# A change to a kernel

A Trainium2 kernel in raw Bass. Each change is traced through the code before it is run; then its result is given, and at the end why.

## The inputs

From the reference program:

~~~python
D_MODEL = 1024
BATCH = 1
SEQ = 512
DEPTH = 1
NSA_HEADS = 8
NSA_KV_GROUPS = 2
NSA_HPG = NSA_HEADS // NSA_KV_GROUPS
NSA_HEAD_DIM = 64
CMP_BLOCK = 32
CMP_STRIDE = 16
CMP_HIDDEN = 256
SLC_BLOCK = 64
SLC_COUNT = 16
WINDOW = 512
Q_BLOCK = 128
ROPE_THETA = 500000.0
ROPE_DIM = NSA_HEAD_DIM // 4
RET_HEADS = 4
RET_HEAD_DIM = 128
RET_CHUNK = 128
RET_ROT_BASE = 10000.0
MLP_HIDDEN = 4 * D_MODEL
NORM_EPS = 1e-6
NEG = -1e30
BIG = 1e30
NSA_Q_W = NSA_HEADS * NSA_HEAD_DIM
NSA_KV_W = NSA_KV_GROUPS * NSA_HEAD_DIM
RET_W = RET_HEADS * RET_HEAD_DIM
IN_SIZES = (NSA_Q_W, NSA_KV_W, NSA_KV_W, NSA_KV_W, NSA_KV_W, NSA_KV_W, NSA_KV_W, 3 * NSA_HEADS,
            RET_W, RET_W, RET_W, RET_W, D_MODEL, D_MODEL)
IN_WIDTH = sum(IN_SIZES)
CHUNK = 64
HEAD_DIM = 64
FOX_HEADS = 8
DSA_HEADS = 8
IDX_HEADS = 8
IDX_DIM = 32
TOPK_MAX = 256
ROPE_FRACTION = 4
D_FF = 2816
N_SUBLAYERS = 3
FOX_WIDTH = FOX_HEADS * HEAD_DIM
DSA_WIDTH = DSA_HEADS * HEAD_DIM
D_IN = sum(IN_SIZES_2)
def setup_inputs(seed=0):
    out = dict(first_inputs(seed))
    for name, value in second_inputs(seed + 1).items():
        if name != "x":
            out[name + "_2"] = value
    return out
def setup_inputs(seed=0):
    import zlib
    import numpy as np
    out = dict(_drawn_inputs(seed))
    spreads = {}
    factors = {'norm_mix': 3.777,
     'cmp_pos_k': 8.0,
     'cmp_pos_v': 3.876,
     'norm_mlp': 3.072,
     'norm_final': 2.802,
     'ada_b_2': 3.493,
     'norm_g_2': 4.241,
     'fox_f_bias_2': 64.0,
     'fox_qk_g_2': 8.0,
     'dsa_qk_g_2': 8.0}
    for name, (base, spread) in spreads.items():
        noise = np.random.default_rng([zlib.crc32(name.encode()), seed]).standard_normal(out[name].shape)
        drawn = base * np.exp(spread * noise) if base else spread * noise
        out[name] = jnp.asarray(drawn.astype(out[name].dtype))
    for name, factor in factors.items():
        out[name] = (out[name] * factor).astype(out[name].dtype)
    return out
~~~

## The kernel

This version passes the check below. Parts that the changes do not touch are left out, as marked.

~~~python
import math
from contextlib import ExitStack
import numpy as np
import concourse.bass as bass
from concourse import mybir
F32 = mybir.dt.float32
F32R = mybir.dt.float32r
I32 = mybir.dt.int32
ALU = mybir.AluOpType
ACT = mybir.ActivationFunctionType
AX = mybir.AxisListType.X
P = 128
S = 512
NT = S // P
D = 1024
KD = D // P
# ... lines 17 to 20 left out
NEG = -1e30
# ... lines 22 to 29 left out
N_CMP = (S - 32) // 16 + 1
CMP_S = 16
C_ID, C_MEAN, C_HD128, C_HD64, C_PN, C_PR, C_PI, C_CAUSAL, C_ADM, C_CMP, C_MISC = [i * P for i in range(11)]
# ... lines 33 to 35 left out
C_END = C_EPS + 1
V_MIX, V_MLP, V_FINAL, V_G2, V_C, V_ADAB = 0, 8, 16, 24, 48, 56
V2_PEK, V2_PEV, V2_FQ, V2_FK, V2_DQ, V2_DK, V2_N = 0, 16, 32, 33, 34, 35, 36
def weight_stream():
    at, n = {}, 0
# ... lines 41 to 45 left out
        at[name] = n
# ... lines 47 to 49 left out
def proj_blocks():
    rope = lambda t, i, trig, perm, scale=1.0: ("rope", t, i, trig, perm, scale)
    nsa = [("B", W1["q"] + 128 * b, 256, True, [rope("qT", 2 * b + c, 0, C_PN, 0.125) for c in range(2)]) for b in range(2)]
# ... lines 53 to 60 left out
    fox = [("B", W2["fq"] + 256 * b, 128, False, [("norm", "fqT", 2 * b + c, 0) for c in range(2)]) for b in range(2)]
    fox += [("B", W2["fk"] + 256 * b, 128, False, [("norm", "fkT", 2 * b + c, 1) for c in range(2)]) for b in range(2)]
    fox += [("G", 48, "rowS", 2)]
    dsa = [("K", W2["dk"], 0, False, [("normrope", "dkT", 0, 3, 0, C_PN), rope("ikT", 0, 1, C_PI)])]
# ... lines 65 to 88 left out
def mix_kernel(nc, T, out):
    with ExitStack() as ctx:
# ... lines 91 to 94 left out
        def sb(name, shape, dt=F32, at=None):
            size = int(np.prod(shape[1:])) * 4
            if at is None:
                at = used[0]
                used[0] += (size + 31) // 32 * 32
                assert used[0] <= 229344, used[0]
            return nc.alloc_sbuf_tensor_at(name, list(shape), dt, offset=at)
        KB = 1024
        xT = sb("xT", [P, KD, S])
        hhi = sb("hhi", [P, KD, S], F32R)
        hlo = sb("hlo", [P, KD, S], F32R)
# ... lines 106 to 108 left out
        R = used[0]
        used[0] += 64 * KB
        hidhi = sb("hidhi", [P, 16, S], F32R, R)
        hidlo = sb("hidlo", [P, 16, S], F32R, R + 32 * KB)
        xrow = sb("xrow", [P, NT, D], F32, R + 32 * KB)
        t4 = lambda name, at, n=4, dt=F32: sb(name, [P, n, S], dt, R + at * KB)
# ... lines 115 to 123 left out
        kshift = sb("kshift", [P, 2, S], F32, R + 24 * KB)
        blkhi = sb("blkhi", [P, CMP_S, 62], F32R, R + 52 * KB)
        blklo = sb("blklo", [P, CMP_S, 62], F32R, R + 56 * KB)
        partb = sb("partb", [P, KD, S], F32, R + 44 * KB)
        mixlo1 = sb("mixlo1", [P, KD, S], F32R, R + 44 * KB)
        mixhi1 = sb("mixhi1", [P, KD, S], F32R, R)
# ... lines 130 to 138 left out
        sel = t4("sel", 52, 4, F32R)
# ... lines 140 to 142 left out
        FThl = sb("FThl", [P, S], F32R, R + 44 * KB)
# ... lines 144 to 148 left out
        mixhi2 = sb("mixhi2", [P, KD, S], F32R, R)
        O2 = {"a": (t4("foxhi", 0, 4, F32R), t4("foxlo", 8, 4, F32R)),
              "b": (t4("dsahi", 16, 4, F32R), t4("dsalo", 24, 4, F32R))}
        trig = sb("trig", [P, 2, 2, S])
        cst = sb("cst", [P, C_END])
# ... lines 154 to 158 left out
        st = sb("st", [P, 4, S])
        tmp = sb("tmp", [P, 4, S])
        rstd = sb("rstd", [P, S])
        rdiag = rstd[:, :].rearrange("p (t n) -> p t n", t=NT)
        early, root = sb("early", [P, 8]), sb("root", [P, 6, NT])
        hidrow = rstd[:, :].rearrange("p (v n) -> p v n", v=2)
        narrowT = rstd
        Pb = sb("Pb", [P, 2, S])
        posi = sb("posi", [P, S], I32, used[0])
        PT = sb("PT", [P, 2, S])
# ... lines 169 to 175 stand in the diff
        blkf = tmp[:, 2:4, :].rearrange("p a n -> p (a n)")[:, 0:CMP_S * 62].rearrange("p (s c) -> p s c", s=CMP_S)
        gsig2 = sb("gsig2", [P, 2, S], F32, used[0])
        wsm = sb("wsm", [P, KD, 48], F32, None)
        wsmhi = sb("wsmhi", [P, KD, 48], F32R)
        wsmlo = sb("wsmlo", [P, KD, 48], F32R)
        rows = Pb[:, :, :].rearrange("p a n -> p (a n)")
        P3 = [st, tmp, trig[:, :, :, :].rearrange("p a b n -> p (a b) n")]
# ... lines 183 to 187 left out
        ps = ctx.enter_context(nc.psum_tensor("ps", [P, 8, S], F32))
        col = lambda c, n=1: cst[:, c:c + n]
        ident = cst[:, C_ID:C_ID + P]
# ... lines 191 to 213 left out
        dve = sem("dve_chain")
# ... lines 215 to 224 left out
        mx_ready, ix_sel = sem("mx_ready"), sem("ix_sel")
# ... lines 226 to 230 left out
        BL = dict(zip(("nsa", "rq", "rk", "rvg", "fox", "dsa"), proj_blocks()))
# ... lines 232 to 244 left out
        for name in BL:
            p = P0[name]
            for turn in PLAN[name][1]:
                for kind, v in turn:
                    post_event[name, kind, v] = p
# ... lines 250 to 268 left out
        mm = 0
# ... lines 270 to 294 left out
        UNITS1 = [(i, cc, b) for i in range(NT) for cc in range(2) for b in range(3)]
        BLOCKS1 = [1 if b == 0 else i + 1 for i, cc, b in UNITS1]
        TURNS1 = [sum(BLOCKS1[:u]) for u in range(len(UNITS1) + 1)]
        WIDTH1 = [N_CMP if b == 0 else (i + 1) * P for i, cc, b in UNITS1]
        UNITS2 = [("fox", i, cc) for i in reversed(range(NT)) for cc in range(2)]
        UNITS2 += [("dsa", i, cc) for i in range(NT) for cc in range(2)]
        BLOCKS2 = [i + 1 for _, i, _ in UNITS2]
# ... lines 302 to 305 left out
        at_qk, at_max, at_exp, at_nrm, at_tr, at_pt, at_pv, at_hi, at_done = (
            {ph: sem(f"{ph}_{w}") for ph in ("nsa", "fd")} for w in ("qk", "max", "exp", "nrm", "tr", "pt", "pv", "hi", "done"))
        mb_g, mb_p, mb_sig, mb_m = (sem(n) for n in ("mb_g", "mb_p", "mb_sig", "mb_m"))
        ma_g, ma_p, ma_sig, ma_m, ma_t, ma_hi = (sem(n) for n in ("ma_g", "ma_p", "ma_sig", "ma_m", "ma_t", "ma_hi"))
        masks_ready = sem("masks_ready")
# ... lines 311 to 325 left out
        def _(sp):
# ... lines 327 to 363 left out
            def load_rows(name, w, k0):
                s0 = AT[name]
                K = DOWN_K[name]
# ... lines 367 to 476 left out
        def _(pe):
# ... lines 478 to 485 left out
            def turn_vectors():
# ... lines 487 to 489 left out
                pe.transpose(ps[:, 3, 0:V2_N], rows[0:V2_N, P:2 * P], cst[0:V2_N, C_ID:C_ID + V2_N]).then_inc(vec_turned, 1)
# ... lines 491 to 507 left out
            def projection(name, hn):
# ... lines 509 to 513 left out
                def bank(x):
# ... lines 515 to 519 left out
                for n in range(len(blocks) + 2):
                    if n < len(blocks):
                        b = blocks[n]
                        if b[0] == "B":
                            banks = [bank(g + c) for c in range(2)]
                            for q in range(2):
                                pe.wait_ge(w_split, s + 1)
                                hi, lo = slab(s)
                                for c in range(2):
                                    for k in range(4):
# ... lines 530 to 532 left out
                                        cc = slice(P * c, P * c + P)
# ... lines 534 to 651 left out
            def compress_out():
# ... lines 653 to 655 left out
                for kv in range(2):
                    for hc in range(2):
                        at = (2 * kv + hc) * 64
                        mm = pe.transpose(ps[:, 7, at:at + 62], hidrow[0:62, kv, P * hc:P * hc + P], cst[0:62, C_ID:C_ID + 62])
                mm.then_inc(cm_turn, 1)
                pe.wait_ge(cm_hidT, 1)
                for kv in range(2):
                    for g in range(2):
                        gs = slice(64 * g, 64 * g + 64)
                        for hc in range(2):
                            hid = hidc[:, kv, hc, N_CMP * g:N_CMP * (g + 1)]
                            if kv == 0:
                                mm = pe.matmul(ps[gs, 7, 0:N_CMP], cmpw2[:, 0, hc, :], hid, start=hc == 0, stop=hc == 1)
                            else:
                                mm = pe.matmul(ps[0:N_CMP, 7, 128 + 64 * g:192 + 64 * g], hid, cmpw2[:, 1, hc, :],
# ... lines 671 to 680 left out
            def index_unit(u):
# ... lines 682 to 685 left out
                for a, h in enumerate(heads):
# ... lines 687 to 713 left out
            def nsa_attention():
                def score_pair(u, p):
                    i, cc, b = UNITS1[u]
                    n, x = WIDTH1[u], 4 * u + 2 * p
                    if x >= 2:
                        pe.wait_ge(at_exp["nsa"], x - 1)
                    for g in range(2):
# ... lines 721 to 732 stand in the diff
                        pe.wait_ge(at_nrm["nsa"], u + 1)
                    if t >= 2:
                        pe.wait_ge(at_pt["nsa"], t - 1)
                    for p in range(2):
                        for g in range(2):
                            mm = pe.transpose(ps[0:nk, 3 + t % 2, (2 * g + p) * P:(2 * g + p + 1) * P],
                                              P3[u % 3][:, 2 * p + g, j * P:j * P + nk], ident)
                    mm.then_inc(at_tr["nsa"], 1)
                def values(u, j):
                    i, cc, b = UNITS1[u]
                    t, nk = TURNS1[u] + j, min(P, WIDTH1[u])
                    if u % 6 == 0 and u > 0:
                        pe.wait_ge(at_done["nsa"], u // 6)
                    pe.wait_ge(at_pt["nsa"], t + 1)
                    for g in range(2):
                        v = vcmp[0:N_CMP, 64 * g:64 * g + 64] if b == 0 else \
                            vrow[:, j, 128 * (b - 1) + 64 * g:128 * (b - 1) + 64 * g + 64]
                        mm = pe.matmul(ps[64 * g:64 * g + 64, 5, 256 * cc:256 * cc + 256], v,
                                       SQ[t % 4][0:nk, 256 * g:256 * g + 256], start=b == 0,
                                       stop=b == 2 and j == BLOCKS1[u] - 1)
                    mm.then_inc(at_pv["nsa"], 1)
                def branch_b(d, k0, k1):
                    branch("mixb1", d, k0, k1, O1["b"], (rt_done, 4))
                n = len(UNITS1)
# ... lines 757 to 808 left out
            def forget_keys():
                pe.wait_ge(pj_ev, GEND["dsa"])
                pe.wait_ge(pj_dve, PEND["dsa"])
                pe.wait_ge(f_scan, 1)
                pe.matmul(ps[:, 5, :], twice[:, :], FT, start=True, stop=True).then_inc(f_copied, 1)
            def fd_attention():
                def score_pair(u, p):
                    kind, i, cc = UNITS2[u]
                    n, c, x = (i + 1) * P, 2 * cc + p, 4 * u + 2 * p
                    if x >= 2:
                        pe.wait_ge(at_exp["fd"], x - 1)
# ... lines 820 to 840 stand in the diff
                        pe.wait_ge(at_nrm["fd"], u + 1)
                    if t >= 2:
                        pe.wait_ge(at_pt["fd"], t - 1)
                    for p in range(2):
                        for g in range(2):
                            mm = pe.transpose(ps[:, 3 + t % 2, (2 * g + p) * P:(2 * g + p + 1) * P],
                                              P3[u % 3][:, 2 * p + g, j * P:j * P + P], ident)
                    mm.then_inc(at_tr["fd"], 1)
                def values(u, j):
                    kind, i, cc = UNITS2[u]
                    t = TURNS2[u] + j
                    if u % 2 == 0 and u > 0 and j == 0:
                        pe.wait_ge(at_done["fd"], u // 2)
                    pe.wait_ge(at_pt["fd"], t + 1)
                    if kind == "fox":
                        for p in range(2):
                            for g in range(2):
                                c = 2 * cc + p
# ... lines 859 to 862 left out
                    else:
                        for g in range(2):
                            mm = pe.matmul(ps[64 * g:64 * g + 64, 5, 256 * cc:256 * cc + 256], dvrow[:, j, :],
                                           SQ[t % 4][:, 256 * g:256 * g + 256], start=j == 0, stop=j == i)
                    mm.then_inc(at_pv["fd"], 1)
                def filler(r, a, b):
                    for q in range(4 * FILL2[r] + a, 4 * FILL2[r] + b):
                        branch("mixa2", q // 4, q % 4, q % 4 + 1, O2["a"], (at_done["fd"], NT))
                n = len(UNITS2)
                for r in range(n + 2):
                    nb = BLOCKS2[r - 2] if r >= 2 else 0
# ... lines 874 to 1011 left out
            projection("nsa", 0)
            projection("rq", 0)
            compress_hidden(0)
            projection("rk", 0)
            compress_hidden(1)
            projection("rvg", 0)
# ... lines 1018 to 1024 stand in the diff
            nsa_attention()
            mix_last("mixa1", O1["a"], (at_done["nsa"], NT))
            down("out1", mixhi1, mixlo1, mx_ready, 0,
                 lambda m: pe.wait_ge(ma_m if m < 2 else ma_sig, 8) if m in (0, 1, 6, 7) else None)
            norm(1)
            up(0)
            down("down0", hidhi, hidlo, up_ready, 0, lambda m: pe.wait_ge(up_relu, 12 + m + 1) if m < 4 else pe.wait_ge(mod_summed, 2))
# ... lines 1032 to 1039 left out
            projection("fox", 3)
            projection("dsa", 3)
            forget_keys()
            fd_attention()
            mix_last("mixb2", O2["b"], (at_done["fd"], 2 * NT))
# ... lines 1045 to 1056 left out
        def _(sc):
# ... lines 1058 to 1081 left out
            def norm(n, late=None):
                if n == 0:
                    sc.wait_ge(ld_misc, 16)
                    sc.activation(early[:, 0:1], col(C_EPS), ACT.Sqrt)
# ... lines 1086 to 1092 left out
                    sc.activation(root[:, 0, :], early[:, 1:1 + NT], ACT.Sqrt, bias=col(C_EPS), scale=1.0 / D).then_inc(n_root, 1)
# ... lines 1094 to 1101 left out
                else:
# ... lines 1103 to 1111 left out
                    sc.activation(root[:, n, :], ps[:, 0, 0:NT], ACT.Sqrt, bias=col(C_EPS)).then_inc(n_root, 1)
# ... lines 1113 to 1121 left out
            def projection(name, hooks={}):
# ... lines 1123 to 1126 left out
                for n in range(len(BL[name]) + 2):
                    if n in hooks:
                        hooks[n]()
                    if n < len(BL[name]):
                        b = BL[name][n]
                        if b[0] == "K":
                            sc.wait_ge(pj_ev, GEND["fox"])
                            sc.activation(ikrow.rearrange("p t (a d) -> p t a d", a=4),
                                          rowS[:, :, 8:40].unsqueeze(2).broadcast_to([P, NT, 4, 32]), ACT.Copy)
                            for t in range(NT):
                                sc.wait_ge(*OUT_DONE[g])
                                sc.activation(dvrow[:, t, :], ps[:, g % 4, 64:128], ACT.Copy)
                                sc.activation(dkrow[:, t, :].rearrange("p (a d) -> p a d", a=2),
                                              ps[:, g % 4, 0:64].unsqueeze(1).broadcast_to([P, 2, 64]), ACT.Copy)\
                                  .then_inc(pj_ev, 1)
                                g += 1
                        for c in (b[4] if b[0] in "BK" else ()):
# ... lines 1144 to 1153 left out
                            else:
                                if SLOT_FREE[name, v]:
                                    sc.wait_ge(pj_dve, SLOT_FREE[name, v])
                                scale = c[5] if c[0] == "rope" else 1.0
                                a = sc.activation(st[:, v % 4, :], o, ACT.Copy, scale=scale)
# ... lines 1159 to 1183 left out
                    for kind, _ in turns[n]:
                        if kind == "ms":
                            sc.wait_ge(pj_post, p + 1)
                            sc.activation(SQ[root % 4], ps[:, 4 + p % 4, :], ACT.Sqrt, bias=col(C_EPS)).then_inc(pj_root, 1)
# ... lines 1188 to 1196 left out
            def retention():
                for h in range(4):
# ... lines 1199 to 1204 left out
                    sc.activation(PT[:, h % 2, :], ps[:, 5 + h % 2, :], ACT.Sqrt, bias=col(C_EPS)).then_inc(rt_root, 1)
                    if h >= 1:
                        retention_high(h - 1)
            def shift_dmas(kv):
                for g in range(2):
                    src = kvT[64 * g:64 * g + 64, kv, :]
                    sc.dma_start(kshift[0:64, g, :], src).then_inc(cm_shift, 16)
                    sc.dma_start(kshift[64:128, g, 0:S - 1], src[:, 1:S]).then_inc(cm_shift, 16)
            def nsa_attention():
                def exponentials(u, p):
                    for g in range(2):
                        h = 2 * p + g
                        x = 4 * u + h
# ... lines 1218 to 1224 stand in the diff
                    sc.wait_ge(at_tr["nsa"], t + 1)
                    if t >= 4:
                        sc.wait_ge(at_pv["nsa"], t - 3)
                    sc.activation(SQ[t % 4][0:nk, :], ps[0:nk, 3 + t % 2, :], ACT.Copy).then_inc(at_pt["nsa"], 1)
                def outputs(i):
                    sc.wait_ge(at_pv["nsa"], TURNS1[6 * i + 6])
                    sc.activation(O1["a"][0][:, :, i * P:(i + 1) * P], ps[:, 5, :].rearrange("p (c n) -> p c n", c=4),
                                  ACT.Copy).then_inc(at_hi["nsa"], 1)
                n = len(UNITS1)
                for r in range(n + 2):
# ... lines 1235 to 1245 left out
                    if r < n:
                        if r % 2:
                            high(AT["mixb1"] + r // 2 + SLOTS)
                        if r % 6 in (2, 3):
# ... lines 1250 to 1253 left out
                            sc.activation(gsig[:, c, :], ps[:, 6 + c, :], ACT.Tanh, scale=0.5).then_inc(mb_sig, 1)
# ... lines 1255 to 1268 left out
            def fd_attention():
                def exponentials(u, p):
                    n = BLOCKS2[u] * P
                    for g in range(2):
                        h = 2 * p + g
                        x = 4 * u + h
# ... lines 1275 to 1281 stand in the diff
                    sc.wait_ge(at_tr["fd"], t + 1)
                    if t >= 4:
                        sc.wait_ge(at_pv["fd"], t - 3)
                    sc.activation(SQ[t % 4], ps[:, 3 + t % 2, :], ACT.Copy).then_inc(at_pt["fd"], 1)
                def outputs(o):
                    i = 3 - o if o < 4 else o - 4
                    sc.wait_ge(at_pv["fd"], TURNS2[2 * o + 2])
                    sc.activation(O2["ab"[o // 4]][0][:, :, i * P:(i + 1) * P], ps[:, 5, :].rearrange("p (c n) -> p c n", c=4),
                                  ACT.Copy).then_inc(at_hi["fd"], 1)
                def index_relu(u):
# ... lines 1292 to 1296 left out
                    sc.activation(rel[u % 2][:, :, 0:w], ps[:, 6:8, 0:w], ACT.Relu, scale=32 ** -0.5).then_inc(ix_relu, 1)
                def filled(r):
                    for d in range(FILL2[r], FILL2[r + 1]):
# ... lines 1300 to 1302 left out
                        if step == 1:
# ... lines 1304 to 1306 left out
                            sc.activation(gsig2[:, c, :], ps[:, 6 + c, :], ACT.Tanh, scale=0.5).then_inc(mb_sig, 1)
                n = len(UNITS2)
                for r in range(n + 2):
                    nb = BLOCKS2[r - 2] if r >= 2 else 0
# ... lines 1311 to 1326 left out
            def forget():
                z, e = score[0:8, 0, :], score[0:8, 1, :]
                sc.wait_ge(pj_ev, GEND["fox"])
                sc.activation(z, narrowT[0:8, :], ACT.Identity, bias=foxb[:, 0:1]).then_inc(f_z, 1)
                sc.wait_ge(f_e, 1)
                sc.activation(e, e, ACT.Exp, scale=-1.0).then_inc(f_l, 1)
                sc.wait_ge(f_e, 2)
                sc.activation(e, e, ACT.Ln).then_inc(f_l, 1)
            def forget_keys():
                sc.wait_ge(f_copied, 1)
                sc.activation(FThl[:, :], ps[:, 5, :], ACT.Copy).then_inc(f_hi, 1)
# ... lines 1338 to 1360 left out
            def ffn_up(f, h):
                u0 = 22 * f + 12 * h
                def chunks(i, units=(0, 0)):
                    at = lambda c, k: i * 2 + (u0 + c + k)
# ... lines 1365 to 1374 left out
                    for c in range(2):
                        sc.wait_ge(ff_m2, at(c, 1))
# ... lines 1377 to 1389 left out
            def small_weights(count, parts):
                for lo, src in parts:
                    sc.dma_start(wsm[:, :, lo:lo + src.shape[2]], src).then_inc(ld_wsm, 16)
            sc.dma_start(cst[:, 0:C_HD128], T["consts"][:, 0:C_HD128]).then_inc(ld_cst, 16)
            for t in range(NT):
                sc.dma_start(xrow[:, t, :], T["x"][0, t * P:(t + 1) * P, :]).then_inc(ld_x[t], 16)
            with nc.allow_non_contiguous_dma(reason="9 narrow columns"):
                sc.dma_start(cst[:, C_MISC:C_END], T["consts"][:, C_MISC:C_END]).then_inc(ld_misc, 16)
            vectors = [(V_MIX, T["norm_mix"][0]), (V_MLP, T["norm_mlp"][0]), (V_FINAL, T["norm_final"]),
                       (V_G2, T["norm_g_2"][0].rearrange("s d -> (s d)")), (V_C, T["c_2"][0]), (V_ADAB, T["ada_b_2"][0])]
            for at, v in vectors:
                n = v.shape[0] // P
                sc.dma_start(rows[at:at + n, 0:P], v.rearrange("(r p) -> r p", p=P)).then_inc(ld_rows, 16)
            for at, v in ((V2_PEK, T["cmp_pos_k"][0]), (V2_PEV, T["cmp_pos_v"][0])):
                sc.dma_start(rows[at:at + CMP_S, P:2 * P], v.rearrange("(s l) d -> s (l d)", l=2)).then_inc(ld_rows, 16)
            for at, v in ((V2_FQ, T["fox_qk_g_2"][0]), (V2_DQ, T["dsa_qk_g_2"][0])):
                for half in range(2):
                    sc.dma_start(rows[at:at + 2, P + 64 * half:P + 64 * half + 64], v).then_inc(ld_rows, 16)
            sc.dma_start(foxb[:, :], T["fox_f_bias_2"][0].rearrange("(h a) -> h a", a=1)).then_inc(ld_rows, 16)
            sc.dma_start(posi[:, :], T["positions"].broadcast_to([P, S])).then_inc(ld_pos, 16)
            sc.dma_start(cst[:, C_HD128:C_MISC], T["consts"][:, C_HD128:C_MISC]).then_inc(ld_rest, 16)
# ... lines 1411 to 1437 left out
            sc.wait_ge(pj_dve, PEND["nsa"])
            sc.wait_ge(pj_ev, GEND["nsa"])
# ... lines 1440 to 1454 left out
            sc.wait_ge(pj_ev, GEND["nsa"])
# ... lines 1456 to 1469 left out
            sc.dma_start(posi[:, :], T["positions_2"].broadcast_to([P, S])).then_inc(ld_pos, 16)
# ... lines 1471 to 1493 left out
        def _(v_):
            ve = v_
            chain = [0]
            def link(ins):
                chain[0] += 1
                ins.then_inc(dve, 1)
# ... lines 1500 to 1504 left out
            def norm(n):
                a, b, q = tmp[:, 0, :], tmp[:, 1, :], SQUARES
                for x, (out_, in0, in1, square, add) in enumerate(((a, q[2], q[3], 4, 0), (b, q[4], q[5], 6, 0),
                                                                   (a, a, q[6], 7, 1), (b, b, q[7], 8, 2), (a, a, b, 8, 4)) if n else ()):
                    ve.wait_ge(n_sq, 8 * (n - 1) + square)
                    if add:
                        ve.wait_ge(n_add, 5 * (n - 1) + add)
                    ve.tensor_tensor(out_, in0, in1, ALU.add).then_inc(n_add, 1)
# ... lines 1513 to 1567 left out
            def projection(name, table_base, hooks={}):
# ... lines 1569 to 1572 left out
                for n in range(len(BL[name]) + 2):
# ... lines 1574 to 1585 left out
                    for kind, v in turns[n]:
                        c = chunks[v]
                        if kind == "ms":
# ... lines 1589 to 1596 left out
                        else:
# ... lines 1598 to 1606 left out
                            ve.tensor_tensor(BUF[c[1]][:, c[2], :], tmp[:, 0, :], tmp[:, 1, :], ALU.add)\
                              .then_inc(pj_dve, 1)
                        p += 1
            def retention():
# ... lines 1611 to 1616 left out
                for h in range(4):
                    for j in range(NT):
                        n = S - j * P
# ... lines 1620 to 1627 left out
            def compress_blocks(kv):
# ... lines 1629 to 1632 left out
                for g in range(2):
                    v = kshift[:, g, :].rearrange("p (c t) -> p t c", t=16)
                    for a in range(2):
                        last = ve.tensor_tensor(
                            blkf[:, 8 * a:8 * a + 8, N_CMP * g:N_CMP * (g + 1)], v[:, 0:16:2, a:a + N_CMP],
                            vec2[:, pe_col + 8 * a:pe_col + 8 * a + 8].unsqueeze(2).broadcast_to([P, 8, N_CMP]), ALU.add)
# ... lines 1639 to 1644 left out
            def compress_out():
# ... lines 1646 to 1648 left out
                ve.memset(kcmpT[:, N_CMP:32], 0.0).then_inc(cm_done, 1)
                ve.wait_ge(cm_out, 1)
                ve.tensor_copy(kcmpT[:, 0:N_CMP], ps[:, 7, 0:N_CMP]).then_inc(cm_done, 1)
                ve.tensor_copy(vcmp[0:N_CMP, :], ps[0:N_CMP, 7, P:2 * P]).then_inc(cm_done, 1)
            def nsa_attention():
                def maxima(u, p):
                    for g in range(2):
                        h = 2 * p + g
# ... lines 1657 to 1664 stand in the diff
                    gate = gates[:, i, :].rearrange("p (g c b) -> p c g b", g=2, c=4)[:, 2 * cc:2 * cc + 2, :, b]
                    ve.wait_ge(at_exp["nsa"], 4 * u + 4)
                    link(ve.reciprocal(q, ssum[:, u % 4, :]))
                    q22 = q.rearrange("p (c g) -> p c g", c=2)
                    link(ve.tensor_tensor(q22, q22, gate, ALU.mult))
                    for h in range(4):
                        w = P3[u % 3][:, h, 0:WIDTH1[u]]
                        ins = ve.tensor_scalar(w, w, q[:, h:h + 1], None, ALU.mult)
                    ins.then_inc(at_nrm["nsa"], 1)
                def outputs(i):
                    ve.wait_ge(at_hi["nsa"], i + 1)
                    hi, lo = (t[:, :, i * P:(i + 1) * P] for t in O1["a"])
                    ve.tensor_tensor(lo, ps[:, 5, :].rearrange("p (c n) -> p c n", c=4), hi.bitcast(F32), ALU.subtract)\
                      .then_inc(at_done["nsa"], 1)
                def branch_b(d):
                    n, c = d // 6, d % 2
                    ve.wait_ge(*one_done(mb_p, "mixb1", n, c, 3))
# ... lines 1682 to 1687 stand in the diff
                ve.wait_ge(rt_done, 4)
                n = len(UNITS1)
                for r in range(n + 2):
                    if r >= 8 and r % 6 == 2:
                        outputs(r // 6 - 1)
                    if r < n:
# ... lines 1694 to 1701 left out
            def mix_last(name, part, hi, lo):
                b8 = 8 if name[-1] == "2" else 0
                for n in range(4):
# ... lines 1705 to 1710 left out
                    for c in range(2):
                        ve.wait_ge(ma_m, b8 + 2 * n + c + 1)
                        ve.scalar_tensor_tensor(out=tmp[:, c, :], in0=part[2 * n + c], scalar=0.5, in1=tmp[:, c, :],
                                                op0=ALU.mult, op1=ALU.add).then_inc(ma_t, 1)
                    for c in range(2):
                        ve.wait_ge(ma_hi, b8 + 2 * n + c + 1)
                        ve.tensor_tensor(lo[2 * n + c], tmp[:, c, :], hi[:, 2 * n + c, :].bitcast(F32),
                                         ALU.subtract).then_inc(mx_ready, 1)
            def fd_attention():
                def maxima(u, p):
                    for g in range(2):
                        h = 2 * p + g
# ... lines 1723 to 1730 stand in the diff
                    link(ve.reciprocal(q, ssum[:, u % 4, :]))
                    for h in range(4):
                        w = P3[u % 3][:, h, 0:BLOCKS2[u] * P]
                        ins = ve.tensor_scalar(w, w, q[:, h:h + 1], None, ALU.mult)
                    ins.then_inc(at_nrm["fd"], 1)
                def outputs(o):
                    i = 3 - o if o < 4 else o - 4
                    ve.wait_ge(at_hi["fd"], o + 1)
                    hi, lo = (t[:, :, i * P:(i + 1) * P] for t in O2["ab"[o // 4]])
                    ve.tensor_tensor(lo, ps[:, 5, :].rearrange("p (c n) -> p c n", c=4), hi.bitcast(F32), ALU.subtract)\
                      .then_inc(at_done["fd"], 1)
                def filled(r):
                    for d in range(FILL2[r], FILL2[r + 1]):
                        n, c = d // 6, d % 2
                        if d % 6 >= 4:
                            ve.wait_ge(*one_done(mb_p, "mixa2", n, c, 3))
                            ve.wait_ge(mb_sig, 8 + 2 * n + c + 1)
                            ve.scalar_tensor_tensor(out=part2[2 * n + c], in0=gsig2[:, c, :], scalar=1.0, in1=ps[:, 6 + c, :],
                                                    op0=ALU.add, op1=ALU.mult).then_inc(mb_m, 1)
                n = len(UNITS2)
# ... lines 1751 to 1770 left out
            def forget():
                z, e, mn = score[0:8, 0, :], score[0:8, 1, :], selx[0:8, 3, :]
                link(ve.tensor_copy(twice[:, :], cst[0:8, C_ID:C_ID + P]))
                ve.tensor_copy(twice[:, 32:40], cst[0:8, C_ID:C_ID + 8])
# ... lines 1775 to 1778 left out
                ve.tensor_scalar(e, e, 1.0, None, ALU.add).then_inc(f_e, 1)
                ve.wait_ge(f_l, 2)
                ve.tensor_tensor_scan(FT, mn, e, 0.0, ALU.add, ALU.subtract).then_inc(f_scan, 1)
            def forget_low():
                ve.wait_ge(f_hi, 1)
                ve.tensor_tensor(FThl[32:40, :], ps[32:40, 5, :], FThl[32:40, :].bitcast(F32), ALU.subtract).then_inc(f_ready, 1)
            def index_prepare():
                ve.tensor_copy(sel[:, 0, 0:P], cst[:, C_ADM:C_ADM + P]).then_inc(ix_sel, 1)
                link(ve.tensor_scalar(selr[:, :], cst[:, C_ID:C_ID + 8], -1.0, None, ALU.mult))
                link(ve.tensor_scalar(selr[32:40, :], cst[32:40, C_ID + 32:C_ID + 40], -1.0, None, ALU.mult))
# ... lines 1789 to 1791 left out
            def index_sums(u):
# ... lines 1793 to 1796 left out
                for a, h in enumerate(heads):
                    r, iw = rel[u % 2][:, a % 2, a // 2 * n:a // 2 * n + n], rowS[:, i, 40 + h:41 + h]
                    if h == 0:
                        ins = ve.tensor_scalar(w, r, iw, None, ALU.mult)
                    else:
                        ve.wait_ge(ix_acc, SUMS[u] + a)
                        ins = ve.scalar_tensor_tensor(out=w, in0=r, scalar=iw, in1=w, op0=ALU.mult, op1=ALU.add)
                    ins.then_inc(ix_acc, 1)
            def select(x):
# ... lines 1806 to 1811 left out
                elif step == N_SELECT - 1:
                    ve.tensor_scalar(sel[:, i, 0:(i + 1) * P], w, (NEG + TAKEN) / 2, NEG, ALU.is_gt, ALU.mult)\
                      .then_inc(ix_sel, 1)
# ... lines 1815 to 1818 left out
            def down(name, scale=None):
                for m in range(KD):
                    ve.wait_ge(*DOWN_DONE[name, m])
                    if scale is None:
                        ve.tensor_tensor(xT[:, m, :], xT[:, m, :], ps[:, m, :], ALU.add).then_inc(x_ready, 1)
                    else:
                        ve.scalar_tensor_tensor(out=xT[:, m, :], in0=ps[:, m, :], scalar=scale[:, m:m + 1], in1=xT[:, m, :],
                                                op0=ALU.mult, op1=ALU.add).then_inc(x_ready, 1)
            def modulation(start, end):
                for u in range(start, end):
# ... lines 1829 to 1831 left out
                    if k == 0:
                        if b >= 2:
                            ve.wait_ge(mod_turned, b - 1)
                        ins = ve.tensor_scalar(total, w, c, None, ALU.mult)
                    else:
                        ve.wait_ge(mod_added, u)
                        ins = ve.scalar_tensor_tensor(out=total, in0=w, scalar=c, in1=total, op0=ALU.mult, op1=ALU.add)
                    ins.then_inc(mod_added, 1)
            def modulation_sum(b):
                ve.wait_ge(mod_turned, b + 1)
                ins = ve.tensor_reduce(mod[:, KD * b:KD * b + KD],
                                       ps[:, 4:6, :].rearrange("p a (m n) -> p (a m) n", n=P), AX, ALU.add)
                ins.then_inc(mod_summed, 1)
# ... lines 1845 to 1849 left out
                link(ve.tensor_tensor(mod[:, mine], mod[:, mine], vec[:, V_ADAB + 24 * j:V_ADAB + 24 * j + 24], ALU.add))
                link(ve.scalar_tensor_tensor(out=geff[:, 8 * j:8 * j + 8], in0=mod[:, 24 * j + 8:24 * j + 16], scalar=1.0,
                                             in1=vec[:, V_G2 + 8 * j:V_G2 + 8 * j + 8], op0=ALU.add, op1=ALU.mult))
# ... lines 1853 to 1855 left out
            def up(h):
                counts, unit = ((MOD_UP0, 0), (MOD_UP1, 32))[h]
                sums = ({8: 0, 15: 1}, {2: 2, 6: 3, 15: 4})[h]
                for n in range(16):
                    c, at = n % 4, 16 * h + n + 1
                    ve.wait_ge(up_relu, at)
                    if n >= 4:
                        ve.wait_ge(up_ready, at - 4)
                    ve.tensor_tensor(tmp[:, c, :], st[:, c, :], st[:, c, :], ALU.mult).then_inc(up_t, 1)
                    ve.wait_ge(up_hi, at)
# ... lines 1866 to 1871 left out
            def ffn_up(f, h):
                u0 = 22 * f + 12 * h
                def chunks(i, first=False):
                    at = lambda c: i * 2 + (u0 + c + 1)
                    for c in range(2):
                        ve.wait_ge(ff_sig, at(c))
                        ve.tensor_tensor(tmp[:, c, :], ps[:, c, :], st[:, c, :], ALU.mult).then_inc(ff_m1, 1)
                    for c in range(2):
# ... lines 1880 to 1883 left out
                        ve.wait_ge(ff_m1, at(c))
# ... lines 1885 to 1887 left out
                    for c in range(2):
                        ve.wait_ge(ff_hi, at(c))
# ... lines 1890 to 1905 left out
            def ffn(f, scale):
                for h in range(2):
# ... lines 1908 to 1910 left out
                    down(f"f{f + 1}down{h}", scale)
# ... lines 1912 to 1915 left out
                ve.wait_ge(wsm_hi, b + 1)
                ve.tensor_tensor(wsmlo[:, :, 0:n], wsm[:, :, 0:n], wsmhi[:, :, 0:n].bitcast(F32), ALU.subtract)\
                  .then_inc(wsm_ready, 1)
            ve.wait_ge(ld_cst, 16)
            copy_x((3, 2))
            norm(0)
            ve.wait_ge(cond_sig, 1)
# ... lines 1923 to 1931 stand in the diff
            projection("rq", 0)
            compress_hidden(0)
            compress_blocks(1)
            projection("rk", 0)
            compress_hidden(1)
            projection("rvg", 0)
# ... lines 1938 to 1954 left out
            projection("fox", 4)
            projection("dsa", 4, {1: forget})
# ... lines 1957 to 1963 left out
def constants():
    c = np.zeros((P, C_END), np.float32)
    r = np.arange(P)
    c[:, C_ID:C_ID + P] = np.eye(P)
# ... lines 1968 to 1970 left out
    for at, width, rot in ((C_PN, 64, 16), (C_PR, 128, 128), (C_PI, 32, 8)):
        half = rot // 2
        for m in range(P):
            d = m % width
            if d < half:
                c[m + half, at + m] = -1.0
            elif d < rot:
                c[m - half, at + m] = 1.0
    c[:, C_CAUSAL:C_CAUSAL + P] = np.where(r[None, :] <= r[:, None], 0.0, NEG)
    c[:, C_ADM:C_ADM + P] = np.where(r[None, :] // 64 <= r[:, None] // 64, 0.0, NEG)
    for i in range(NT):
        t = i * P + r
        end = 16 * np.arange(N_CMP) + 31
        c[:, C_CMP + 32 * i:C_CMP + 32 * i + N_CMP] = np.where(end[None, :] <= t[:, None], 0.0, NEG)
# ... lines 1985 to 1990 left out
    for n, (inv, width) in enumerate(((inverse(500000.0, 16), 64), (inverse(10000.0, 128), 128), (inverse2(16), 64),
# ... lines 1992 to 1998 left out
def decay_table():
    g = 1.0 - 2.0 ** (-5.0 - np.arange(4))
    rel = np.arange(S)[None, :] - np.arange(P)[:, None]
    t = np.where(rel[:, None, :] >= 0, g[None, :, None] ** np.maximum(rel, 0)[:, None, :], 0.0)
    return np.ascontiguousarray(t.reshape(P, 4 * S).astype(np.float32))
# ... lines 2004 to 2020 left out
~~~

## The check

Each version is built for the chip and then run in the instruction-level simulator with its race detector on. The run must end, and the outputs must be finite and agree with the reference within bounds. A version can fail by a data race, a semaphore race, a deadlock, NaN or inf, wrong values, a read of memory that it has not written, or a refusal by the build. The simulator fills memory that was never written with NaN and refuses most reads of bytes that still belong to an earlier tile.

## Change 1, to the kernel above

~~~diff
--- before.py
+++ after.py
@@ -169,7 +169,7 @@
         SQ = [Pb[:, 0, :], Pb[:, 1, :], PT[:, 0, :], PT[:, 1, :]]
         selr = sb("selr", [P, 8], F32R)
         twice = sb("twice", [8, P])
-        cstr = sb("cstr", [P, 3, P], F32R)
+        cmask = sb("cmask", [P, S])
         nmax, ssum, rcpg = sb("nmax", [P, 4, 4]), sb("ssum", [P, 4, 4]), sb("rcpg", [P, 4, 4])
         posf = tmp[:, 3, :]
         SQUARES = [st[:, 0, :], st[:, 1, :], st[:, 2, :], st[:, 3, :], tmp[:, 2, :], tmp[:, 3, :], st[:, 0, :], st[:, 1, :]]
@@ -721,12 +721,7 @@
                         rows_ = slice(64 * g, 64 * g + 64)
                         k = kcmpT[rows_, 0:32] if b == 0 else kvT[rows_, 1 + b, 0:n]
                         pe.matmul(ps[:, (x + g) % 3, 0:k.shape[-1]], qT[rows_, 2 * cc + p, i * P:(i + 1) * P], k,
-                                  start=True, stop=False)
-                    mask = cstr[:, 2, 32 * i:32 * i + 32] if b == 0 else cstr[:, 1, :]
-                    at = 0 if b == 0 else i * P
-                    for g in range(2):
-                        pe.matmul(ps[:, (x + g) % 3, at:at + mask.shape[-1]], cstr[:, 0, :], mask, start=False, stop=True)\
-                          .then_inc(at_qk["nsa"], 1)
+                                  start=True, stop=True).then_inc(at_qk["nsa"], 1)
                 def turn(u, j):
                     t, nk = TURNS1[u] + j, min(P, WIDTH1[u])
                     if j == 0:
@@ -820,21 +815,18 @@
                     for g in range(2):
                         rows_ = slice(64 * g, 64 * g + 64)
                         q, k = (fqT, fkT[rows_, c, 0:n]) if kind == "fox" else (dqT, dkT[rows_, 0, 0:n])
-                        pe.matmul(ps[:, (x + g) % 3, 0:n], q[rows_, c, i * P:(i + 1) * P], k, start=True, stop=False)
+                        mm = pe.matmul(ps[:, (x + g) % 3, 0:n], q[rows_, c, i * P:(i + 1) * P], k, start=True,
+                                       stop=kind == "dsa")
+                        if kind == "dsa":
+                            mm.then_inc(at_qk["fd"], 1)
+                    if kind == "dsa":
+                        return
                     if x == 0:
                         pe.wait_ge(f_ready, 1)
-                    if kind == "dsa" and cc == 0 and p == 0:
-                        pe.wait_ge(ix_sel, i + 1)
                     for g in range(2):
-                        bank = ps[:, (x + g) % 3, :]
-                        if kind == "fox":
-                            h = 2 * c + g
-                            pe.matmul(bank[:, 0:n], selr[:, h:h + 1].broadcast_to([P, P]), FThl[:, 0:n], start=False,
-                                      stop=False)
-                            mm = pe.matmul(bank[:, i * P:n], cstr[:, 0, :], cstr[:, 1, :], start=False, stop=True)
-                        else:
-                            mm = pe.matmul(bank[:, 0:n], cstr[:, 0, :], sel[:, i, 0:n], start=False, stop=True)
-                        mm.then_inc(at_qk["fd"], 1)
+                        h = 2 * c + g
+                        pe.matmul(ps[:, (x + g) % 3, 0:n], selr[:, h:h + 1].broadcast_to([P, P]), FThl[:, 0:n], start=False,
+                                  stop=True).then_inc(at_qk["fd"], 1)
                 def turn(u, j):
                     t = TURNS2[u] + j
                     if j == 0:
@@ -1018,7 +1010,6 @@
             compress_out()
             retention()
             pe.wait_ge(cm_done, 3)
-            pe.wait_ge(masks_ready, 1)
             pe.wait_ge(cond_ready, 1)
             pe.wait_ge(rt_sd, 16)
             pe.wait_ge(rt_root, 4)
@@ -1218,7 +1209,7 @@
                         sc.wait_ge(at_max["nsa"], x + 1)
                         if u >= 3 and h == 0:
                             sc.wait_ge(at_tr["nsa"], TURNS1[u - 2])
-                        sc.activation(P3[u % 3][:, h, 0:WIDTH1[u]], ps[:, x % 3, 0:WIDTH1[u]], ACT.Exp,
+                        sc.activation(P3[u % 3][:, h, 0:WIDTH1[u]], ps[:, x % 3, 0:WIDTH1[u]], ACT.Exp, scale=-1.0,
                                       bias=nmax[:, u % 4, h:h + 1], accum_out=ssum[:, u % 4, h:h + 1]).then_inc(at_exp["nsa"], 1)
                 def copy_turned(u, j):
                     t, nk = TURNS1[u] + j, min(P, WIDTH1[u])
@@ -1275,7 +1266,7 @@
                         sc.wait_ge(at_max["fd"], x + 1)
                         if u >= 3 and h == 0:
                             sc.wait_ge(at_tr["fd"], TURNS2[u - 2])
-                        sc.activation(P3[u % 3][:, h, 0:n], ps[:, x % 3, 0:n], ACT.Exp,
+                        sc.activation(P3[u % 3][:, h, 0:n], ps[:, x % 3, 0:n], ACT.Exp, scale=-1.0,
                                       bias=nmax[:, u % 4, h:h + 1], accum_out=ssum[:, u % 4, h:h + 1]).then_inc(at_exp["fd"], 1)
                 def copy_turned(u, j):
                     t = TURNS2[u] + j
@@ -1657,8 +1648,11 @@
                         ve.wait_ge(at_qk["nsa"], 4 * u + h + 1)
                         if u >= 4 and h == 0:
                             ve.wait_ge(at_exp["nsa"], 4 * (u - 3))
-                        ve.tensor_reduce(nmax[:, u % 4, h:h + 1], ps[:, (4 * u + h) % 3, 0:WIDTH1[u]], AX, ALU.max,
-                                         negate=True).then_inc(at_max["nsa"], 1)
+                        i, cc, b = UNITS1[u]
+                        scores = ps[:, (4 * u + h) % 3, 0:WIDTH1[u]]
+                        mask = col(C_CMP + 32 * i, N_CMP) if b == 0 else cmask[:, S - WIDTH1[u]:S]
+                        ve.tensor_tensor_reduce(scores, scores, mask, -1.0, -2.0 * NEG, ALU.add, ALU.min,
+                                                nmax[:, u % 4, h:h + 1]).then_inc(at_max["nsa"], 1)
                 def normalise(u):
                     i, cc, b = UNITS1[u]
                     q = rcpg[:, u % 4, :]
@@ -1682,6 +1676,7 @@
                     ve.wait_ge(mb_sig, 2 * n + c + 1)
                     ve.scalar_tensor_tensor(out=partb[:, 2 * n + c, :], in0=gsig[:, c, :], scalar=1.0, in1=ps[:, 6 + c, :],
                                             op0=ALU.add, op1=ALU.mult).then_inc(mb_m, 1)
+                ve.wait_ge(masks_ready, 1)
                 ve.wait_ge(pj_ev, GEND["nsa"])
                 first = gates[:, 0, :].rearrange("p (h b) -> p h b", b=3)[:, :, 0]
                 link(ve.tensor_scalar(first, first, col(C_AV), None, ALU.mult))
@@ -1723,8 +1718,12 @@
                         ve.wait_ge(at_qk["fd"], 4 * u + h + 1)
                         if u >= 4 and h == 0:
                             ve.wait_ge(at_exp["fd"], 4 * (u - 3))
-                        ve.tensor_reduce(nmax[:, u % 4, h:h + 1], ps[:, (4 * u + h) % 3, 0:BLOCKS2[u] * P], AX, ALU.max,
-                                         negate=True).then_inc(at_max["fd"], 1)
+                        kind, i, cc = UNITS2[u]
+                        n = BLOCKS2[u] * P
+                        scores = ps[:, (4 * u + h) % 3, 0:n]
+                        mask = cmask[:, S - n:S] if kind == "fox" else sel[:, i, 0:n].bitcast(F32)
+                        ve.tensor_tensor_reduce(scores, scores, mask, -1.0, -2.0 * NEG, ALU.add, ALU.min,
+                                                nmax[:, u % 4, h:h + 1]).then_inc(at_max["fd"], 1)
                 def normalise(u):
                     q = rcpg[:, u % 4, :]
                     ve.wait_ge(at_exp["fd"], 4 * u + 4)
@@ -1923,9 +1922,8 @@
             ve.tensor_tensor(vec[:, V_C:V_C + 8], vec[:, V_C:V_C + 8], geff[:, 0:8], ALU.mult).then_inc(cond_ready, 1)
             trig_tables(0)
             ve.wait_ge(ld_rest, 16)
-            for k, c in enumerate((C_ID, C_CAUSAL, C_CMP)):
-                ins = ve.tensor_copy(cstr[:, k, :], cst[:, c:c + P])
-            ins.then_inc(masks_ready, 1)
+            ve.memset(cmask[:, 0:S - P], 0.0)
+            ve.tensor_copy(cmask[:, S - P:S], col(C_CAUSAL, P)).then_inc(masks_ready, 1)
             split_small(0)
             projection("nsa", 0)
             compress_blocks(0)
~~~

### Trace

1. Hunks in order.
 - `cstr` [P,3,P] F32R becomes `cmask` [P,S] F32 (1536 to 2048 bytes a partition).
 - PE `nsa` `score_pair`: the mask matmul goes; the score matmul now has `stop=True` and increments `at_qk`; banks 0-2.
 - PE `fd` `score_pair`: mask matmuls go, with the `ix_sel` wait; dsa increments on its score matmul and returns early.
 - PE loses `masks_ready`.
 - ACT: both Exp calls gain `scale=-1.0`.
 - DVE `maxima`, twice: `tensor_tensor_reduce` in place in PSUM with a mask, accumulating into `nmax`.
 - DVE gains `ve.wait_ge(masks_ready, 1)`.
 - DVE fills `cmask` where it filled `cstr`.

2. Space. Growth is 512 bytes. The total cannot be formed, because several `sb` lines are left out. `posi` and `gsig2` use `used[0]` at their own points, after or before the same neighbours, so their aliases move with them.

3. Arithmetic. The call gives `-1.0`, `-2.0 * NEG`, ALU.add, ALU.min. Read as out = (score + mask) * -1, with a min seeded at 2e30, the bank holds -(s+m) and `nmax` holds -max(s+m). Exp computes func(scale*in + bias) by the Trainium skill's ScalarE page, so exp((s+m) - max). That equals the old value. A compressed row with every end past t has s+m = -1e30 on all 31 columns, giving 1e30 in PSUM, `nmax` 1e30, and exp(0) = 1: finite, sum 31. The seed 2e30 exceeds 1e30, so it never wins. The argument order of the builder's method is not printed; the numbers fit only the reading above.

4. Shapes. u=0: i=0, b=0, width 31, mask `col(C_CMP, 31)`. u=1: i=0, b=1, width 128, `cmask[:, 384:512]`, the causal tile. Last u=23: i=3, b=2, width 512, `cmask[:, 0:512]`, 384 zeros and then causal. For fox u=0, i=3, n=512; for u=7, i=0, n=128. For dsa i=2, `sel[:, 2, 0:384]`. All masks but the compressed ones end at the diagonal tile, as the old `at = i * P` did. The compressed matmul still writes 32 columns; only 31 are read.

5. Operand legality. in0 and out are PSUM fp32, in1 is SBUF fp32 (`sel` through `bitcast(F32)`). The PSUM page allows VectorE one PSUM tensor input and 4-byte writes, so one PSUM input beside one SBUF mask is legal.

6. Banks. Can PE overwrite a bank that DVE now writes? Score x uses bank x%3. Pair x=2 writes banks 2 and 0 after `at_exp` >= 1, when score 0 has gone through DVE and ACT. Pair x=4 writes banks 1 and 2 after `at_exp` >= 3, covering scores 1 and 2. The last nsa pair, x=94, writes banks 1 and 2 after 93 exps, covering scores 91 and 92. DVE's write precedes its `at_max` increment, and ACT waits `at_max` >= x+1 before reading. Closed by the `at_exp` wait.

7. `at_qk` counts. nsa: two increments per pair, one per g, 4 per unit; `maxima` waits 4u+h+1. fd fox: two from the `selr` matmuls; dsa: two from the score matmuls. For dsa the only wait that the early `return` skips is `f_ready`, which guards x == 0, a fox pair. In fox, g=0's increment follows its final accumulation. Counts agree.

8. Writers of `cmask`. The memset covers 0:384, and the copy covers 384:512 and increments `masks_ready`. DVE waits on it at the head of `nsa_attention`. The VectorE page says same-engine program order does not make a read-after-write safe; this wait, on the later of two in-order instructions, does. The `fd` phase follows much later. The causal source is under `ld_rest`. Closed.

9. PE's lost `masks_ready` wait. It also implied DVE was past `trig_tables`. PE still waits `cm_done` >= 3, incremented in `compress_out`, which DVE issues later. Covered.

10. Does `sel` have a wait before its new DVE reader? Writers are DVE: `index_prepare` for block 0 and `select`'s last step, both `.then_inc(ix_sel, 1)`. Formerly PE waited `ix_sel` >= i+1 and DVE's read of the bank followed that. Now no printed DVE line waits on `ix_sel`. An indirect order exists: `maxima(u,0)` waits `at_qk` >= 4u+1; PE's pair x=4u waited `at_exp` >= 4u-1; that exp needed `at_max` 4u-1, the maximum of score 4u-2. So any `sel` write issued before that maximum of unit u-1 is complete, given DVE's strict FIFO. For i=0, u=8, `index_prepare` precedes eight fox units if it stands before the loop. For i=3, u=14, the select must be issued before score 54's maximum, or have a linked instruction such as those of `normalise` between.

11. Where the last select step lies is in lines left out (the DVE `fd` loop). If it sits immediately ahead of `maxima(u,0)`, the read is a race; if it is issued before that maximum of unit u-1, or a `link` intervenes, it is ordered. `normalise` holds a link on its reciprocal each unit, which makes an intervening wait likely. No printed line shows a failure.

12. `nmax` reuse: slot u%4, guarded by `at_exp` >= 4(u-3) as before. Exp into `P3` and the `ssum` accumulation keep their guards.

13. Weighing. Arithmetic, banks, counts and `cmask` order close. The riskiest new access is DVE's read of `sel`, ordered by the `at_qk` to `at_exp` to `at_max` chain for writes issued before that maximum of unit u-1, with the final placement unseen. A pass is the forecast; a data race there is the main alternative.

Verdict before the run: it passes the check (chance of passing: 66 in 100).

### Result

The version failed with a data race.

~~~text
RaceCondition: Single-core race (core 0)
READ(sel_92) without proper synchronization with prior op WRITE(sel_92) which is DVE instruction #1284, but this READ is only synchronized with DVE instructions through #1283.
Prior Instruction I-15111 : DVE TensorScalarPtr wait:S[dve_chain]>=297 out=[dt.float32r@sel_92_set+1536:[[2048, 128], [1, 512]]] in=[dt.float32@score_94_set+512:[[1024, 128], [1, 512]], -1500000000000000200000000000000, -1000000000000000000000000000000] op0=AluOpType.is_gt reverse0=False op1=AluOpType.mult reverse1=False apply_transpose=False is_tensor_scalar_addr=False is_scalar_tensor_tensor=False is_tensor_tensor_scan=False negate_second_output=False  update:S[ix_sel]++1
Current Instruction I-15116 : DVE TENSOR_TENSOR_REDUCE_ADD_MIN wait:S[fd_exp]>=44 out=[dt.float32@ps_set+1024:[[4096, 128], [1, 512]], dt.float32@nmax_124_set+8:[[16, 128], [1, 1]]] in=[dt.float32@ps_set+1024:[[4096, 128], [1, 512]], dt.float32@sel_92_set+1536:[[2048, 128], [1, 512]], 2000000000000000000000000000000, -1] isa_opcode=174 verify=True op_name=TENSOR_TENSOR_REDUCE_ADD_MIN rd1_en=True subdim=0 shape=CustomDveShape.TTSS imm2=0.0 row=1 perf_max=0 stateful=False 
  Fi
~~~

## Trying a fix

Steps 10 and 11 name the fault: DVE reads `sel` without `ix_sel`. `fd_exp` 44, `nmax`+8 and `sel`+1536 give u=14, h=0, block 3; write #1284 is uncovered by #1283. DVE needs the deleted PE wait at its own read; PE no longer reads `sel`.

~~~diff
--- before.py
+++ after.py
@@ -1721,4 +1721,6 @@
                         kind, i, cc = UNITS2[u]
                         n = BLOCKS2[u] * P
+                        if kind == "dsa" and cc == 0 and h == 0:
+                            ve.wait_ge(ix_sel, i + 1)
                         scores = ps[:, (4 * u + h) % 3, 0:n]
                         mask = cmask[:, S - n:S] if kind == "fox" else sel[:, i, 0:n].bitcast(F32)
~~~

The wait counts the mask write of block i, and later reads of that block follow it on DVE. The counts are those of the old PE wait, which preceded the scores that `maxima` needs, so every counted write already stood earlier on DVE and no deadlock arises. No space changes. An uncounted increment is ordered after the counted ones. The remaining risk is a second fault behind this one, such as a left-out dependence on the lost PE wait. Chance of passing: 88 in 100.

The patched version passed the check.

The pass confirms that a wait on `ix_sel` at DVE's own read closes the reported race, and that no second fault lay behind it in the check; the patched version was not run on a chip. The patch cures the fault. It adds one wait for each dsa block i and keeps the whole of the change: the masks stay on DVE and PE stays free of `ix_sel`. Strictly, the old PE wait stood after the score matmuls and before the mask matmuls that raised `at_qk`.

## Why change 1 failed

The rule comes from the Trainium skill's VectorE page: issue order on one engine does not make a read-after-write safe. Before the change PE read the mask and waited for `ix_sel` first, so the write had completed when its reader ran.

Harm on a chip is unclear: the page measures stale reads of a tile's tail and of a `[P,1]` scalar, and says one intervening DVE op removes them; the read here starts at column 0 and takes the full width of the block.

The trace in hindsight. Step 11 went wrong in its weighing. It named the right read and the right condition, and then played them down with "`normalise` holds a link on its reciprocal each unit, which makes an intervening wait likely". That assumed a wait between the select write and `maxima(14, 0)`; the printed text of `normalise` does not say that it runs there.

Step 10 already had what was needed: no printed DVE line waits on `ix_sel`, and the chain covers only writes issued before score 54's maximum. The last step of `select` increments `ix_sel`, not `dve`, so a later wait on `dve` covers its write only through a linked instruction issued after it.

Step 13 repeated that limit, with the final placement unseen, and still forecast a pass. Its findings on banks, on the `at_qk` counts, on the seed and on the `cmask` order agree with the pass of the patched version.

To carry over. When a change moves a read from another engine onto the engine that writes the buffer, and drops the old reader's semaphore wait, require a wait or an explicit drain before the new read that covers that write's completion, directly or through a chain of waits. A chain counts only for writes issued no later than the instruction it reaches on the writing engine.
